# A change to a kernel

A Trainium2 kernel in raw Bass. Each change is traced through the code before it is run; then its result is given, and at the end why.

## The inputs

From the reference program:

~~~python
D_MODEL = 1024
BATCH = 1
SEQ = 256
DEPTH = 2
GRID_W = 64
CTX_LEN = 256
N_MIXERS = 4
Q_BLOCK = 128
ROPE_BASE = 10000.0
EPS = 1e-6
ADA_CHUNKS = 6
RET_HEADS = 4
RET_DK = D_MODEL // RET_HEADS
RET_DV = 2 * RET_DK
RET_CHUNK = 128
DIFF_HEADS = 8
DIFF_DH = D_MODEL // (2 * DIFF_HEADS)
DIFF_DV = 2 * DIFF_DH
NA_HEADS = 16
NA_DH = D_MODEL // NA_HEADS
NA_WIN_H = 8
NA_WIN_W = 16
MLA_HEADS = 16
MLA_Q_RANK = 256
MLA_KV_RANK = 128
MLA_NOPE = 64
MLA_ROPE = 32
MLA_V = 64
MLA_QK = MLA_NOPE + MLA_ROPE
FFN_HIDDEN = -(-8 * D_MODEL // (3 * 256)) * 256
CHUNK = 64
D_FF = 4096
LN_EPS = 1e-5
NORM_EPS = 1e-6
H_A = 4
DK_A = 128
DV_A = 128
CONV_K = 4
A_QK = H_A * DK_A
A_V = H_A * DV_A
H_B = 4
D_B = 128
B_PREV = 8
REL_CLIP = 128
B_W = H_B * D_B
H_C = 8
HKV_C = 2
G_C = H_C // HKV_C
D_C = 64
WINDOW = 128
C_PREV = WINDOW // CHUNK
C_Q = H_C * D_C
C_KV = HKV_C * D_C
N_BRANCH = 3
IN_SPLITS = (A_QK, A_QK, A_V, H_A, H_A, A_V, B_W, B_W, B_W, C_Q, C_KV, C_KV)
D_IN = sum(IN_SPLITS)
def setup_inputs(seed=0):
    out = dict(first_inputs(seed))
    for name, value in second_inputs(seed + 1).items():
        if name != "x":
            out[name + "_2"] = value
    return out
def setup_inputs(seed=0):
    import zlib
    import numpy as np
    out = dict(_drawn_inputs(seed))
    spreads = {}
    factors = {'ret_norm_g': 8.0,
     'diff_q_norm_g': 8.0,
     'diff_k_norm_g': 8.0,
     'diff_lambda': 8.0,
     'diff_subln_g': 25.116,
     'b_in_2': 8.0,
     'a_log_2': 4.779,
     'gdn_norm_g_2': 44.279,
     'rel_bias_2': 29.55,
     'sinks_2': 30.62,
     'b_gate_2': 8.0}
    for name, (base, spread) in spreads.items():
        noise = np.random.default_rng([zlib.crc32(name.encode()), seed]).standard_normal(out[name].shape)
        drawn = base * np.exp(spread * noise) if base else spread * noise
        out[name] = jnp.asarray(drawn.astype(out[name].dtype))
    for name, factor in factors.items():
        out[name] = (out[name] * factor).astype(out[name].dtype)
    return out
~~~

## The kernel

This version passes the check below. Parts that the changes do not touch are left out, as marked.

~~~python
import math
from contextlib import ExitStack
import numpy as np
import concourse.bass as bass
from concourse import mybir
F32 = mybir.dt.float32
F32R = mybir.dt.float32r
ALU = mybir.AluOpType
ACT = mybir.ActivationFunctionType
AX = mybir.AxisListType.X
P = 128
D = 1024
DC = D // P
T = 256
TT = 2 * T
CTX, LAT = slice(0, T), slice(T, TT)
EPS = 1e-6
LN_EPS = 1e-5
RET_H, RET_VB = 4, 4
FFN_B = 22
FF_B = 32
LAMBDA_INIT = 0.8 - 0.6 * math.exp(-0.3)
ALPHA = 4.0 ** 0.25
LAYERS2 = 2
# ... lines 25 to 30 stand in the diff
         ("w_out", 4, 4), ("ff2_in", 32, 32), ("ff2_out", 16, 4)]
N1 = sum(t for _, t, _ in FIRST)
G1 = sum(g for _, _, g in FIRST)
NL = sum(t for _, t, _ in LAYER)
GL = sum(g for _, _, g in LAYER)
NORMS = 4 + 3 * LAYERS2
TILES = N1 + LAYERS2 * NL + SPLIT
assert NL % 4 == 0 and GL % 2 == 0 and G1 % 2 == 0 and TILES % 4 == 0
# ... lines 39 to 45 left out
C_ADAB, C_RETG, C_DQG, C_DKG, C_SUB, C_COND = 0, 96, 112, 113, 114, 115
NCOL1 = 131
C_LN = [(0, 8), (16, 24), (32, 40)]
C_BIN, C_BG, C_CONV, C_GDN = 48, 77, 101, 149
NCOL2 = 150
R_VB, R_VC, R_BETA, R_A, R_ALOG, R_DT, R_SINK = 0, 512, 640, 644, 648, 652, 656
NROW2 = 664
def build(nc, ws, xt, col1, row1, col2, row2, relb, cst, ret_cst, ret_dist, c64, out):
    KB = 1024
    base = -(-nc.sbuf_base // 64) * 64
    def at(name, shape, kb, dtype=F32):
        return nc.alloc_sbuf_tensor_at(name, shape, dtype, offset=base + int(kb * KB) // 32 * 32)
    raw = at("raw", [P, RAW, 16, P], 0)
    w_lo = at("w_lo", [P, RAW, 16, P], 0, F32R)
    w_hi = at("w_hi", [P, SPLIT, 16, P], 32, F32R)
    X = at("X", [P, DC, TT], 48)
    h_hi = at("h_hi", [P, DC, TT], 64, F32R)
    h_lo = at("h_lo", [P, DC, TT], 80, F32R)
# ... lines 64 to 70 left out
    ident, ones, ones64, rot_ret, rot_diff, swap64 = (cs[:, i, :] for i in range(6))
# ... lines 72 to 75 left out
    silu_c = at("silu_c", [P, DC, 2], 103.1)
    parts_sum = at("parts_sum", [4, 2], 103.16)
    eps_col = at("eps_col", [P, 2], 103.44)
    lgam = at("lgam", [P, 8], 103.2)
    lam = at("lam", [P, 4], 103.3)
    small = at("small", [P, 16], 103.4)
    softx = at("softx", [P, 2, 16], 103.5)
    rr = at("rr", [P, TT], 104)
# ... lines 84 to 89 stand in the diff
    DM = at("DM", [P, RET_H, 4, T], AR + 64)
    rope_r = at("rope_r", [P, 2, 2, T], AR + 80)
    dist = at("dist", [P, 4, 4, T], AR + 32)
    expd = at("expd", [P, 2, 4, T], AR + 48)
    rtmp = at("rtmp", [P, 2, 2, T], AR + 84)
    att = at("att", [P, 2, 6, T], AR + 84)
    nrm = at("nrm", [P, 2, TT], AR + 96)
    y_hi = at("y_hi", [P, 16, TT], AR + 32, F32R)
# ... lines 98 to 105 left out
    V1 = at("V1", [P, 4, D], AR + 24)
# ... lines 107 to 165 left out
    mrg = X[:, :, CTX]
    m_hi = at("m_hi", [P, DC, T], AR + 76, F32R)
    m_lo = at("m_lo", [P, DC, T], AR + 84, F32R)
    with ExitStack() as ctx:
        ps = ctx.enter_context(nc.psum_tensor("ps", [P, 8, 512], F32))
        def sem(name):
            return ctx.enter_context(nc.semaphore(name))
        raw_full = [sem(f"raw_full{s}") for s in range(RAW)]
        (hi_done, lo_done, tile_used, sums_taken, mod_ready, tables_in, params_in, layer_used,
         x_in, silu_c_ready, operand_ready, silu_ready, gate_ready) = map(sem, (
            "hi_done", "lo_done", "tile_used", "sums_taken", "mod_ready", "tables_in", "params_in",
            "layer_used", "x_in", "silu_c_ready", "operand_ready", "silu_ready", "gate_ready"))
        (mean_ready, sq_ready, square_sum, std_ready, scaled, normed, lgam_exp, lgam_one,
         lgam_ln, decays_exp, decays_ready, lgam_ready) = map(sem, (
            "mean_ready", "sq_ready", "square_sum", "std_ready", "scaled", "normed",
# ... lines 181 to 203 left out
        waits_passed, ada_turned, cond_ready, cols_in, tables_ready, consts_in = map(sem, ("waits_passed", "ada_turned", "cond_ready", "cols_in", "tables_ready", "consts_in"))
        go_copied, block_ready = map(sem, ("go_copied", "block_ready"))
# ... lines 206 to 213 left out
        def tiles(phase, layer, eng, body, first=0, count=None, per=4):
            n0, _, total = PH[phase]
            count = total - first if count is None else count
            turns = count // per
# ... lines 218 to 223 left out
            for u in range(done, count):
                body(0, u, n0 + first + u, layer * (NL // 4))
        ADA_IN_BLOCK = [2, 3, 2, 3]
        ada_before = [ADA_FIRST + 10 * h + sum(ADA_IN_BLOCK[:q]) for h in range(RET_H) for q in range(4)]
        def query_cols(q):
            return slice(T + q * P, T + q * P + P) if q < 2 else slice((q - 2) * P, (q - 1) * P)
        def group(phase, layer, g):
            return layer * GL + g + PH[phase][1]
        def after_norm_input(q, mean=None):
            if mean is None:
                phase, n = {1: ("ret_out", 4), 2: ("ffn_out0", 2), 3: ("diff_out", 4)}[q]
# ... lines 235 to 237 left out
        def raw_slot(s):
            return s % RAW
        def pair(phase, g):
            return 2 * ((PH[phase][1] + g) % 2)
        HALVES = [slice(0, 64), slice(64, P)]
# ... lines 243 to 248 left out
        def _(sp):
            sp.dma_start(cols1[:], col1).then_inc(cols_in, 16)
            for n in range(RAW):
                sp.dma_start(raw[:, n], ws[n]).then_inc(raw_full[n], 16)
            sp.dma_start(X[:], xt).then_inc(x_in, 16)
            with sp.Fori(0, TILES // 4 - 1) as i:
                for u in range(4):
                    sp.wait_ge(tile_used, i * 4 + u + 1 + SPLIT)
                    sp.dma_start(raw[:, u], ws[bass.ds(i * 4 + u + 4, 1)].rearrange("a p b c -> (a p) b c")
                                 ).then_inc(raw_full[u], 16)
            sp.wait_ge(normed, DC * NORMS)
            sp.dma_start(out, X[:, :, LAT]).then_inc(out_done, 16)
            sp.wait_ge(out_done, 16)
        @block.gpsimd
# ... lines 263 to 268 stand in the diff
            for h in range(RET_H):
                pool.wait_ge(decays_exp, 2 * h + 2)
                pool.wait_ge(dist_in, 16)
                nc.gpsimd.tensor_tensor(expd[:], expd[:], dist[:, 2:4], ALU.mult)
                pool.drain()
                nc.gpsimd.tensor_tensor(DM[:, h], expd[:, 0], expd[:, 1], ALU.add).then_inc(decays_ready, 1)
            pool.wait_ge(sums_taken, group("ffn_out0", 0, 2) + 2)
            pool.dma_start(lamv[:], row1[:, 8:264].rearrange("p (a b) -> p a b", b=64)).then_inc(lam_in, 16)
# ... lines 277 to 296 left out
        def _(pe):
# ... lines 298 to 300 left out
            def product(out_, blk, s, rhs_hi, rhs_lo, start, stop):
                mm(out_, w_hi[:, s % SPLIT, blk], rhs_hi, start=start, stop=False)
                mm(out_, w_hi[:, s % SPLIT, blk], rhs_lo, start=False, stop=False)
                return mm(out_, w_lo[:, raw_slot(s), blk], rhs_hi, start=False, stop=stop)
            def product_rows(out_, blk, s, x_hi, x_lo, start, stop):
                mm(out_, x_hi, w_hi[:, s % SPLIT, blk], start=start, stop=False)
                mm(out_, x_hi, w_lo[:, raw_slot(s), blk], start=False, stop=False)
                return mm(out_, x_lo, w_hi[:, s % SPLIT, blk], start=False, stop=stop)
            def wait_tile(s, turn):
                pe.wait_ge(lo_done, turn * 4 + s + 1)
            def wide(phase, layer, rhs_hi, rhs_lo, width, first=0, count=None, ring=False, blocks=None):
# ... lines 312 to 314 left out
                def body(i, u, s, turn):
# ... lines 316 to 319 left out
                    for mi in range(2):
                        o = ps[:, b + mi, 0:TT] if width == TT else ps[:, b, mi * T:(mi + 1) * T]
                        for c in range(DC):
                            if blocks is not None and first + u == 0 and mi == 0:
                                pe.wait_ge(block_ready, blocks + c + 1)
                                pass_wait()
                            ins = product(o, mi * DC + c, s, rhs_hi[:, c, :], rhs_lo[:, c, :], c == 0, c == DC - 1)
                    ins.then_inc(tile_used, 1)
                tiles(phase, layer, pe, body, first, count)
            def values(phase, layer, x_hi, x_lo, nblk, first, count, after=None):
                def body(i, u, s, turn):
# ... lines 331 to 333 left out
                    for kb in range(nblk):
                        o = ps[:, b + kb // 2, (kb % 2) * T:(kb % 2 + 1) * T].rearrange("p (a b) -> p a b", b=P)
                        for c in range(DC):
                            tok = slice(kb * P, kb * P + P)
                            ins = product_rows(o, slice(c, 16, DC), s, x_hi[:, c, tok], x_lo[:, c, tok],
                                               c == 0, c == DC - 1)
                    ins.then_inc(tile_used, 1)
                    if after is not None:
                        after(u)
                tiles(phase, layer, pe, body, first, count, per=4 if after is None else 16)
            def deep(phase, layer, rhs_hi, rhs_lo, width, parts, complete):
                def body(i, u, s, turn):
                    wait_tile(s, turn)
                    q = u % parts
                    if q == 0:
                        pe.wait_ge(sums_taken, group(phase, layer, i * 2 + u // parts + 1))
                    if u == parts - 1:
                        pe.wait_ge(operand_ready, complete)
                        pass_wait()
                    b = pair(phase, u // parts)
                    for mi in range(2):
                        for c in range(DC):
                            ins = product(ps[:, b + mi, 0:width], mi * DC + c, s, rhs_hi[:, q * DC + c, :],
                                          rhs_lo[:, q * DC + c, :], q == 0 and c == 0, q == parts - 1 and c == DC - 1)
                    ins.then_inc(tile_used, 1)
                tiles(phase, layer, pe, body, per=2 * parts)
            def ffn_out(phase, cols):
                width = cols.stop - cols.start
                pe.wait_ge(sums_taken, group(phase, 0, 2))
                def body(first, last):
                    def run(i, u, s, turn):
# ... lines 365 to 371 left out
                        ins.then_inc(tile_used, 1)
# ... lines 373 to 377 left out
            def norm(q, cols, mean=None):
                width = cols.stop - cols.start
                if mean is not None:
                    pe.wait_ge(sums_taken, after_norm_input(q, mean))
                    for c in range(DC):
                        ins = mm(ps[:, 4, 0:width], ones, X[:, c, cols], start=c == 0, stop=c == DC - 1)
                    ins.then_inc(mean_ready, 1)
                for c in range(DC):
                    pe.wait_ge(sq_ready, q * DC + c + 1)
                    ins = mm(ps[:, 5, 0:width], ones, SQ[:, c, 0:width], start=c == 0, stop=c == DC - 1)
                ins.then_inc(square_sum, 1)
            pe.sem_inc(tile_used, SPLIT)
            def ada_rows(t, s, turn, bank_):
                wait_tile(s, turn)
                o = ps[0:4, bank_, 0:T].rearrange("p (a b) -> p a b", b=P)
                for c in range(DC):
                    mm(o, cond4[:, c, :], w_hi[:, s % SPLIT, c:16:DC, :], start=c == 0, stop=False)
                    ins = mm(o, cond4[:, c, :], w_lo[:, raw_slot(s), c:16:DC, :], start=False, stop=c == DC - 1)
                ins.then_inc(tile_used, 1)
            def ada_turn(t, bank_):
                pe.wait_ge(ada_taken, t + 1)
                for mi in range(2):
# ... lines 400 to 418 stand in the diff
            def rotated(r):
                if r == 0:
                    pe.wait_ge(sums_taken, group("ret_qkv", 0, 8) + 2)
                elif r >= 4:
                    pe.wait_ge(rot_taken, r - 3)
                mm(ps[:, 4 + r % 4, :].rearrange("p (a b) -> p a b", b=T), rot_ret, QK[:, 2 * r:2 * r + 2, LAT],
                   start=True, stop=True).then_inc(rot_ready, 1)
            values("ret_qkv", 0, h_hi, h_lo, 4, 8, 8, after=rotated)
            pe.wait_ge(sums_taken, group("ret_qkv", 0, 16) + 2)
            pe.wait_ge(rot_taken, 8)
            def ret_scores(h, part):
                if part == 0 and h:
                    pe.wait_ge(att_decayed, h)
                for kb in range(3 * part, 3 * part + 3):
# ... lines 433 to 437 left out
                if part:
                    ins.then_inc(att_ready, 1)
            def more_ada(t):
                s = PH["ada_rest"][0] + t - ADA_FIRST
                pe.wait_ge(ada_taken, t)
                ada_rows(t, s, 0, 3)
                if t > ADA_FIRST:
                    pe.wait_ge(mod_ready, t - 1)
# ... lines 446 to 480 left out
            pe.wait_ge(mod_ready, ADA_FIRST + ADA_REST - 1)
            ada_turn(ADA_FIRST + ADA_REST - 1, 7)
            head_turned(15)
            pe.wait_ge(ho_copied, 16)
            pe.wait_ge(mod_ready, ADA_FIRST + ADA_REST)
            wide("ret_g", 0, h_hi, h_lo, TT)
            deep("ret_out", 0, y_hi, y_lo, TT, 2, 2)
            norm(1, slice(0, TT))
            wide("ffn_in0", 0, h_hi, h_lo, TT, 0, 4, blocks=DC)
            pe.wait_ge(operand_ready, 3)
            wide("ffn_in0", 0, h_hi, h_lo, TT, 4)
            pe.wait_ge(operand_ready, 4)
            ffn_out("ffn_out0", slice(0, TT))
            norm(2, slice(0, TT))
            wide("diff_in", 0, h_hi[:, :, LAT], h_lo[:, :, LAT], T, 0, 4, blocks=2 * DC)
            pe.wait_ge(operand_ready, 5)
            wide("diff_in", 0, h_hi, h_lo, TT, 4, 4)
            values("diff_in", 0, h_hi, h_lo, 4, 8, 4)
# ... lines 499 to 549 left out
            pe.wait_ge(operand_ready, 6)
# ... lines 551 to 553 left out
            pe.wait_ge(operand_ready, 7)
            wide("ffn_in1", 0, h_hi[:, :, LAT], h_lo[:, :, LAT], T, 4, ring=True)
            pe.wait_ge(operand_ready, 8)
            ffn_out("ffn_out1", slice(0, T))
            with pe.Fori(0, LAYERS2) as layer:
                def have(k):
                    pe.wait_ge(operand_ready, layer * 7 + 9 + k)
# ... lines 561 to 571 left out
                def key_value(i, u, s, turn):
# ... lines 573 to 582 left out
                    ins.then_inc(tile_used, 1)
                tiles("w_in", layer, pe, key_value, 16, 1)
                def rates(i, u, s, turn):
# ... lines 586 to 595 left out
                    ins.then_inc(tile_used, 1)
# ... lines 597 to 610 left out
                def weights():
                    turn = layer * (NL // 4)
                    for k in range(12):
                        s = PH["w_gate"][0] + k
                        b = low_bank("w_gate", k)
                        for j in range(2 * DC):
# ... lines 617 to 622 left out
                            if j == 2 * DC - 1:
                                ins.then_inc(tile_used, 1)
                            yield
                    for u in range(4):
                        s = PH["w_br"][0] + u
                        br = u // 2 + 1
                        for j in range(16):
# ... lines 630 to 638 left out
                            if j == 15:
                                ins.then_inc(tile_used, 1)
# ... lines 641 to 788 left out
                for j in range(2):
                    ins = mm(ps[:, 2 + j, :], ones, osq[:, 2 * j:2 * j + 2, :], start=True, stop=True)
                ins.then_inc(go_sum, 1)
                products(20)
                def branch(i, u, s, turn):
                    wait_tile(s, turn)
                    for half in range(2):
# ... lines 796 to 802 left out
                        ins.then_inc(tile_used if half else half_done, 1)
# ... lines 804 to 807 left out
                norm(layer * 3 + 5, LAT, (layer, 1))
# ... lines 809 to 812 left out
                norm(layer * 3 + 6, LAT, (layer, 2))
        @block.scalar
        def _(act):
            fn = nc.scalar.activation
            def split_hi(s, turn):
                act.wait_ge(raw_full[raw_slot(s)], turn * 16 + 16 * (s // 4 + 1))
                act.wait_ge(tile_used, turn * 4 + s + 1)
                nc.scalar.copy(w_hi[:, s % SPLIT], raw[:, raw_slot(s)]).then_inc(hi_done, 1)
            def only_split(phase, layer, first=0, count=None, per=4):
                tiles(phase, layer, act, lambda i, u, s, turn: split_hi(s + SPLIT, turn), first, count, per)
            def logs_and_exps():
                nc.scalar.preload_act_table_set("natural_log_exp_and_others")
            def inverse_root(v):
                fn(v, v, ACT.Ln)
                act.drain()
                return fn(v, v, ACT.Exp, scale=-0.5)
            def norm(q, cols, gains, hi, mean=None, params=None):
                width = cols.stop - cols.start
                logs_and_exps()
                if params is not None:
                    act.wait_ge(params_in, params)
                if mean is None and q:
                    act.wait_ge(sums_taken, after_norm_input(q))
                for c in range(DC):
                    if mean is not None:
                        act.wait_ge(centred, mean * DC + c + 1)
                    fn(SQ[:, c, 0:width], X[:, c, cols], ACT.Square).then_inc(sq_ready, 1)
                act.wait_ge(square_sum, q + 1)
                j = 0 if mean is None else 1
                fn(rr[:, 0:width], ps[:, 5, 0:width], ACT.Ln, scale=1.0 / D, bias=eps_col[:, j:j + 1])
                act.drain()
                fn(rr[:, 0:width], rr[:, 0:width], ACT.Exp, scale=-0.5).then_inc(std_ready, 1)
                for c in range(DC):
                    act.wait_ge(scaled, q * DC + c + 1)
                    v = SQ[:, c, 0:width] if mean is None else X[:, c, cols]
                    for part, (gain, shift) in gains(c):
                        fn(v[:, part], v[:, part], ACT.Identity, bias=shift, scale=gain)
                    act.drain()
                    nc.scalar.copy(hi[:, c, :], v).then_inc(normed, 1)
            def ada_gains(layer, which, parts):
                def of(c):
                    return [(part, (mod[:, layer, 8 * (which + 1) + c, j:j + 1], mod[:, layer, 8 * which + c, j:j + 1]))
                            for part, j in parts]
                return of
            def ln_gains(j):
                def of(c):
                    g, b = C_LN[j]
                    return [(slice(0, T), (cols2[:, g + c:g + c + 1], cols2[:, b + c:b + c + 1]))]
                return of
            def swiglu(phase, layer, dst, width, number):
                def body(i, u, s, turn):
                    if width == T:
                        split_hi(s + SPLIT, turn)
                    b = pair(phase, u) if width == TT else bank(phase, u)
                    act.wait_ge(tile_used, turn * 4 + s + 1 + SPLIT)
                    act.wait_ge(sums_taken, group(phase, layer, i * 4 + u + 1))
                    fn(dst[:, u % 2, 0:width], ps[:, b, 0:width], ACT.Silu).then_inc(silu_ready, 1)
                    if width == TT:
                        split_hi(s + SPLIT, turn)
                tiles(phase, layer, act, body)
            both = [(CTX, 0), (LAT, 1)]
# ... lines 874 to 885 stand in the diff
            fn(small[:, 8:16], rr[:, 0:8], ACT.Ln).then_inc(lgam_ln, 1)
            def ret_decays(i, u, s, turn):
                split_hi(s + SPLIT, turn)
                h = u // 2
                if u == 1:
                    act.wait_ge(lgam_ready, 1)
                    act.wait_ge(dist_in, 16)
                if u % 2 == 1:
                    if h:
                        act.wait_ge(decays_ready, h)
                    for d in range(2):
                        fn(expd[:, d], dist[:, d], ACT.Exp, scale=lgam[:, 4 * d + h:4 * d + h + 1]
                           ).then_inc(decays_exp, 1)
            tiles("ret_qkv", 0, act, ret_decays, 0, 2 * RET_H, per=2 * RET_H)
            only_split("ret_qkv", 0, 2 * RET_H)
            logs_and_exps()
            def next_ada(t):
                split_hi(PH["ada_rest"][0] + t - ADA_FIRST + SPLIT, 0)
            def head_copy(j):
# ... lines 905 to 907 left out
                nc.scalar.copy(to, ps[:, 2, :].rearrange("p (x y c) -> p x y c", x=2, y=2)).then_inc(ho_copied, 1)
            for j in range(16):
# ... lines 910 to 913 left out
                fn(rstd, softx[:, j % 2, 7:8], ACT.Ln, bias=eps_col[:, 0:1])
                act.drain()
                fn(rstd, rstd, ACT.Exp, scale=-0.5).then_inc(ho_std, 1)
# ... lines 917 to 921 left out
            def gate_silu(i, u, s, turn):
                b = pair("ret_g", u)
                act.wait_ge(tile_used, turn * 4 + s + 1 + SPLIT)
                act.wait_ge(sums_taken, group("ret_g", 0, i * 4 + u + 2))
                fn(gs[:], ps[:, b:b + 2, :], ACT.Silu).then_inc(silu_ready, 1)
                split_hi(s + SPLIT, turn)
            tiles("ret_g", 0, act, gate_silu)
            only_split("ret_out", 0)
            act.wait_ge(mod_scaled, 2)
            norm(1, slice(0, TT), ada_gains(0, 3, both), h_hi)
            swiglu("ffn_in0", 0, fs, TT, 8)
            only_split("ffn_out0", 0, 0, 11)
            norm(2, slice(0, TT), ada_gains(1, 0, both), h_hi)
            only_split("diff_in", 0)
            logs_and_exps()
            act.wait_ge(lam_dot, 1)
            fn(lam[:, 0:2], lam[:, 0:2], ACT.Exp).then_inc(lam_exp, 1)
            act.wait_ge(qk_in, 1)
            for j in range(3):
                fn(SQ1[:, 4 * j:4 * j + 4], QK1[:, 4 * j:4 * j + 4], ACT.Square).then_inc(qk_sq, 1)
            for j in range(3):
                act.wait_ge(qk_sums_taken, 4 * j + 4)
                fn(R1[:, 4 * j:4 * j + 4], R1[:, 4 * j:4 * j + 4], ACT.Ln)
            act.drain()
            for j in range(3):
                fn(R1[:, 4 * j:4 * j + 4], R1[:, 4 * j:4 * j + 4], ACT.Exp, scale=-0.5).then_inc(qk_std, 1)
            def diff_copy(r):
# ... lines 949 to 952 left out
                nc.scalar.copy(PT1[:, h % 2, :, qb * P:qb * P + P], ps[:, r % 2, :].rearrange("p (a b) -> p a b", b=P)
                               ).then_inc(s_copied, 1)
            for r in range(16):
                act.wait_ge(s_max, r + 1)
                for m in range(2):
                    ins = fn(E1[:, r % 2, m], ps[:, 4 + 2 * (r % 2) + m, :], ACT.Exp, bias=softx[:, r % 2, 2 + m:3 + m],
                             scale=0.125, accum_out=softx[:, r % 2, 4 + m:5 + m])
# ... lines 960 to 964 left out
            fn(SO1[:], O1[:], ACT.Square).then_inc(so_sq, 1)
            act.wait_ge(so_var, 1)
            inverse_root(RO1[:]).then_inc(so_std, 1)
            only_split("diff_out", 0)
            norm(3, LAT, ada_gains(1, 3, [(slice(0, T), 1)]), h_hi[:, :, LAT])
            swiglu("ffn_in1", 0, fs, T, 30)
            only_split("ffn_out1", 0, 0, 11)
            with act.Fori(0, LAYERS2) as layer:
# ... lines 973 to 975 left out
                def in_split(i, u, s, turn):
                    split_hi(s + SPLIT, turn)
                    if u == 9:
                        act.wait_ge(za_in, layer + 1)
                        fn(za[:], za[:], ACT.Silu).then_inc(za_ready, 1)
                    elif u == 14:
# ... lines 982 to 984 left out
                        fn(NSQ[:], CV[:, 0:8], ACT.Square).then_inc(n_sq, 1)
                tiles("w_in", layer, act, in_split, per=32)
                act.wait_ge(conv_v, layer + 1)
                fn(CV[:, 8:12], CV[:, 8:12], ACT.Silu).then_inc(conv_silu, 1)
# ... lines 989 to 992 left out
                def gate_out(k, function):
                    s = PH["w_gate"][0] + k
                    b = low_bank("w_gate", k)
                    act.wait_ge(tile_used, weight_turn * 4 + s + 1 + SPLIT)
                    act.wait_ge(sums_taken, group("w_gate", layer, k + 2))
                    for mi in range(2):
                        blk = (2 * k + 8 + mi) % 24
                        ins = fn(gate[:, blk, :], ps[:, b, mi * T:mi * T + T], function,
                                 bias=cols2[:, C_BG + blk:C_BG + blk + 1])
# ... lines 1002 to 1010 left out
                for r in range(12):
                    act.wait_ge(b_max, layer * 12 + r + 1)
                    for qb in range(2):
                        ins = fn(TT2[:, r % 2, qb], TT2[:, r % 2, qb], ACT.Exp, bias=softx[:, r % 2, 2 + qb:3 + qb],
                                 scale=1.0 if r < 4 else 0.125, accum_out=softx[:, r % 2, 4 + qb:5 + qb])
# ... lines 1016 to 1020 left out
                    if r == 1:
                        act.wait_ge(g_lin, layer + 1)
                        fn(bt[:, 2], bt[:, 2], ACT.Exp)
                        fn(bt[:, 3, 0:4], rows2[:, R_ALOG:R_ALOG + 4], ACT.Exp).then_inc(g_exp, 1)
                    elif r == 3:
                        act.wait_ge(g_mid, layer + 1)
                        fn(bt[:, 5], bt[:, 4], ACT.Ln)
                        fn(bt[:, 0], bt[:, 0], ACT.Exp, scale=-1.0).then_inc(g_ln, 1)
# ... lines 1029 to 1038 left out
                fn(gsuf[:], gsuf[:], ACT.Exp).then_inc(gd_exp, 1)
                act.wait_ge(gd_kk, layer + 1)
                fn(gcb[:], ps[:, 2:4, :].rearrange("p b (a c) -> p (b a) c", c=CH), ACT.Exp)
                act.wait_ge(gd_diff, layer + 1)
                fn(DT[:], DT[:], ACT.Exp).then_inc(gd_decay, 1)
                gate_out(7, ACT.Identity)
                next_split(7)
                act.drain()
                fn(gate[:, 8:16], gate[:, 8:16], ACT.Sigmoid)
                fn(gate[:, 16:24], gate[:, 16:24], ACT.Sigmoid).then_inc(gates_ready, 1)
# ... lines 1049 to 1051 left out
                logs_and_exps()
# ... lines 1053 to 1055 left out
                fn(osq[:], oraw[:], ACT.Square).then_inc(go_sq, 1)
# ... lines 1057 to 1060 left out
                only_split("w_br", layer, 4)
                only_split("w_out", layer)
                norm(layer * 3 + 5, LAT, ln_gains(1), l_hi, layer * 3 + 1)
                swiglu("ff2_in", layer, gs2, T, 84)
                only_split("ff2_out", layer)
                norm(layer * 3 + 6, LAT, ln_gains(2), l_hi, layer * 3 + 2)
        @block.vector
        def _(dve):
            tt, ts, stt, copy = (nc.vector.tensor_tensor, nc.vector.tensor_scalar, nc.vector.scalar_tensor_tensor,
                                 nc.vector.tensor_copy)
            def split_lo(s, turn):
                dve.wait_ge(hi_done, turn * 4 + s + 1)
                tt(w_lo[:, raw_slot(s)], raw[:, raw_slot(s)], w_hi[:, s % SPLIT].bitcast(F32), ALU.subtract
                   ).then_inc(lo_done, 1)
            def each(phase, layer, take, first=0, count=None, per=4, split_first=False):
                def body(i, u, s, turn):
                    if split_first:
                        split_lo(s + SPLIT, turn)
                    dve.wait_ge(tile_used, turn * 4 + s + 1 + SPLIT)
                    take(i, u)
                    if not split_first:
                        split_lo(s + SPLIT, turn)
                tiles(phase, layer, dve, body, first, count, per)
            def halves(hi, lo, src):
                copy(hi, src)
                dve.drain()
                return tt(lo, src, hi.bitcast(F32), ALU.subtract)
            def norm(q, cols, hi, lo, mean=None):
                width = cols.stop - cols.start
                r = rr[:, 0:width]
                if mean is not None:
                    dve.wait_ge(mean_ready, mean + 1)
                    ts(r, ps[:, 4, 0:width], 1.0 / D, None, ALU.mult)
                    dve.drain()
                    for c in range(DC):
                        tt(X[:, c, cols], X[:, c, cols], r, ALU.subtract).then_inc(centred, 1)
                    dve.drain()
                dve.wait_ge(std_ready, q + 1)
                for c in range(DC):
                    v = SQ[:, c, 0:width] if mean is None else X[:, c, cols]
                    tt(v, X[:, c, cols], r, ALU.mult).then_inc(scaled, 1)
                v = SQ[:, :, 0:width] if mean is None else X[:, :, cols]
                for c in range(DC):
                    dve.wait_ge(normed, q * DC + c + 1)
                    ins = tt(lo[:, c, :], v[:, c, :], hi[:, c, :].bitcast(F32), ALU.subtract)
                    ins.then_inc(block_ready, 1)
                dve.drain()
                copy(small[:, 15:16], small[:, 14:15]).then_inc(operand_ready, 1)
            def swiglu(phase, layer, gates, prods, hi, lo, width, number):
# ... lines 1110 to 1117 left out
                           ).then_inc(sums_taken, 1)
                each(phase, layer, take, split_first=width == T)
                dve.drain()
                copy(small[:, 15:16], small[:, 14:15]).then_inc(operand_ready, 1)
            dve.sem_inc(sums_taken, 2)
            dve.sem_inc(layer_used, 1)
            nc.vector.memset(small[:], 0.0)
            nc.vector.memset(eps_col[:, 0:1], EPS)
# ... lines 1126 to 1140 stand in the diff
            def one_more(*chunks):
                dve.drain()
                for l, w in chunks:
# ... lines 1144 to 1158 stand in the diff
            dve.wait_ge(lgam_exp, 1)
            ts(rr[:, 0:8], small[:, 0:8], 1.0, None, ALU.add).then_inc(lgam_one, 1)
            dve.wait_ge(lgam_ln, 1)
            ts(rr[:, 8:16], rr[:, 0:8], -1.0, 1e-30, ALU.add, ALU.max)
            dve.drain()
            nc.vector.reciprocal(rr[:, 8:16], rr[:, 8:16])
            dve.drain()
            tt(rr[:, 8:16], rr[:, 8:16], small[:, 0:8], ALU.mult)
            dve.drain()
            tt(small[:, 8:16], small[:, 8:16], rr[:, 8:16], ALU.mult)
            dve.drain()
            stt(lgam[:], lgam[:], 0.0, small[:, 8:16], ALU.min, ALU.subtract).then_inc(lgam_ready, 1)
            def take_qk(i, u):
                b = pair("ret_qkv", u)
                copy(QK[:, bass.ds(i * 8 + 2 * u, 2), :], ps[:, b:b + 2, :]).then_inc(sums_taken, 1)
            def take_v(i, u):
                b = pair("ret_qkv", u)
                dst = V[:, bass.ds(i * 2 + u // 2, 1), :, (u % 2) * T:(u % 2 + 1) * T]
                copy(dst.rearrange("p a b c -> p (a b) c"), ps[:, b:b + 2, :].rearrange("p b (a c) -> p (b a) c", c=T)
# ... lines 1178 to 1199 left out
            def next_ada(t):
                dve.wait_ge(tile_used, PH["ada_rest"][0] + t - ADA_FIRST + 1 + SPLIT)
                ada_copy(t, 3)
                if t > ADA_FIRST:
                    ada_add(t - 1, 7)
                split_lo(PH["ada_rest"][0] + t - ADA_FIRST + SPLIT, 0)
            decays(0)
            for j in range(16):
# ... lines 1208 to 1224 left out
                ts(nrm[:, j % 2], ps[:, j % 2, :], sx[:, 6:7], sx[:, 8:9], ALU.subtract, ALU.mult).then_inc(ho_normed, 1)
                if q % 2:
                    next_ada(t + 2)
            ada_add(ADA_FIRST + ADA_REST - 1, 7)
            one_more((0, 4), (1, 1), (1, 4))
# ... lines 1230 to 1242 left out
            copy(small[:, 15:16], small[:, 14:15]).then_inc(operand_ready, 1)
# ... lines 1244 to 1248 left out
            both = [(CTX, CTX, 0), (LAT, LAT, 1)]
# ... lines 1250 to 1284 left out
            copy(small[:, 15:16], small[:, 14:15]).then_inc(qk_in, 1)
# ... lines 1286 to 1290 left out
            for j in range(3):
                some, gain = slice(4 * j, 4 * j + 4), C_DKG if j else C_DQG
# ... lines 1293 to 1321 left out
            def diff_out_head(h):
                dve.wait_ge(so_ready, h + 1)
                copy(O1[:, h, :], ps[:, 2 + h % 2, 0:T]).then_inc(so_taken, 1)
# ... lines 1325 to 1341 left out
            halves(d_hi[:], d_lo[:], O1[:]).then_inc(operand_ready, 1)
# ... lines 1343 to 1352 left out
            for c in range(DC):
                copy(l_hi[:, c, :], X[:, c, LAT])
                dve.drain()
                tt(l_lo[:, c, :], X[:, c, LAT], l_hi[:, c, :].bitcast(F32), ALU.subtract).then_inc(block_ready, 1)
            dve.drain()
            copy(small[:, 15:16], small[:, 14:15]).then_inc(operand_ready, 1)
            with dve.Fori(0, LAYERS2) as layer:
# ... lines 1360 to 1395 left out
                def take_in(i, u):
# ... lines 1397 to 1416 left out
                    elif u == 16:
                        ts(kc[:, 0, :], ps[:, b, 0:T], cols2[:, C_BIN + 28:C_BIN + 29], None, ALU.add)
                        vv = ps[:, b, T:TT].rearrange("p (a c) -> p a c", c=P)
                        bias = rows2[:, R_VC:R_VC + P].unsqueeze(1).to_broadcast([P, 2, P])
# ... lines 1421 to 1427 left out
                    if u == 7:
                        dve.drain()
                        copy(small[:, 15:16], small[:, 14:15]).then_inc(za_in, 1)
                    elif u == 16:
                        dve.drain()
                        copy(small[:, 15:16], small[:, 14:15]).then_inc(kc_in, 1)
# ... lines 1434 to 1439 left out
                copy(small[:, 15:16], small[:, 14:15]).then_inc(ba_in, 1)
# ... lines 1441 to 1444 left out
                copy(kc[:, 1, :], ps[:, 2, 0:T]).then_inc(kswap_taken, 1)
# ... lines 1446 to 1558 left out
                copy(gsuf[:], ps[:, 4, 8:16]).then_inc(gd_taken, 1)
# ... lines 1560 to 1576 left out
                def part(t, g):
# ... lines 1578 to 1605 left out
                def early_branch(k):
# ... lines 1607 to 1611 left out
                    else:
                        dve.wait_ge(tile_used, layer * NL + PH["w_br"][0] + k // 2 + 1 + SPLIT)
                    branch_half(k)
                for lv in range(1, 6):
                    for g in range(2):
                        dve.wait_ge(inv_p, layer * 12 + lv * 2 + g + 1)
                        copy(part(Pm, g), sums_part(4 + 3 * g)).then_inc(inv_pc, 1)
# ... lines 1619 to 1631 left out
                    for g in range(2):
# ... lines 1633 to 1637 left out
                        else:
                            tt(TU[:, g, 1], TU[:, g, 1], sums_part(5 + g, T), ALU.subtract).then_inc(inv_next, 1)
# ... lines 1640 to 1644 left out
                copy(wT[:], ps[:, 4:6, :].rearrange("p b (a c) -> p (b a) c", c=CH)).then_inc(uw_taken, 1)
                dve.drain()
                next_split(11)
                for n in range(4):
# ... lines 1649 to 1653 left out
                    else:
                        copy(vnew[:, 0], u_n).then_inc(sc_v, 1)
# ... lines 1656 to 1669 left out
                copy(oraw[:], ps[:, 5:7, :].rearrange("p b (a c) -> p (b a) c", c=T)).then_inc(go_copied, 1)
# ... lines 1671 to 1683 left out
                halves(o_hi[:, 0:4, :], o_lo[:, 0:4, :], oA[:]).then_inc(operand_ready, 1)
# ... lines 1685 to 1687 left out
                def last_branch(i, u):
                    for k in (8 + 2 * u, 9 + 2 * u):
                        if k % 2 == 0:
                            dve.wait_ge(half_done, layer * 6 + k // 2 + 1)
                        else:
                            dve.wait_ge(tile_used, layer * NL + PH["w_br"][0] + k // 2 + 1 + SPLIT)
# ... lines 1694 to 1696 left out
                    if u == 1:
                        ins.then_inc(operand_ready, 1)
                tiles("w_br", layer, dve, lambda i, u, s, turn: (last_branch(i, u), split_lo(s + SPLIT, turn)), 4, 2)
                add_mix = scaled_sum("w_out", False, 1.0)
                each("w_out", layer, lambda i, u: add_mix(slice(2 * u, 2 * u + 2), bank("w_out", u)), per=8)
                dve.drain()
                norm(layer * 3 + 5, LAT, l_hi[:], l_lo[:], layer * 3 + 1)
# ... lines 1704 to 1706 left out
                norm(layer * 3 + 6, LAT, l_hi[:], l_lo[:], layer * 3 + 2)
                dve.drain()
                copy(small[:, 15:16], small[:, 14:15]).then_inc(layer_used, 1)
def blocks1024(w):
    return w.reshape(8, P, -1, 2, P).transpose(2, 1, 3, 0, 4).reshape(-1, P, 16, P)
def pairs1024(a, b):
    both = np.stack([a.reshape(8, P, -1, P), b.reshape(8, P, -1, P)], 0)
    return both.transpose(3, 2, 0, 1, 4).reshape(-1, P, 16, P)
def deep_blocks(w):
    return w.reshape(-1, 8, P, 4, 2, P).transpose(3, 0, 2, 4, 1, 5).reshape(-1, P, 16, P)
# ... lines 1717 to 1724 left out
def constants():
    i = np.arange(P)
    ident = np.eye(P)
    ones = np.ones((P, P))
# ... lines 1729 to 1751 left out
    cst = np.concatenate([ident, ones, ones64, partner(P), partner(32), swap, np.cos(ang), np.sin(ang),
# ... lines 1753 to 1771 left out
    c64 = np.concatenate([np.tile(np.concatenate(masks, 1), (2, 1)), same & (i[:, None] <= i[None]),
                          same & (i[:, None] > i[None])], 1).astype(np.float32)
    return cst, rope, dist, c64
def kernel(**inp):
    import concourse.bacc as bacc
    from concourse.bass_utils import run_bass_kernel_spmd
    a = {k: np.asarray(v) for k, v in inp.items()}
    f32 = np.float32
# ... lines 1780 to 1786 stand in the diff
    parts += ffn(0)
    parts += [blocks1024(a["diff_w_in"][0]), blocks1024(a["diff_w_out"][0])]
    parts += ffn(1)
    hid = FF_B * P
    for l in range(LAYERS2):
        for k in ("1", "2"):
            if k == "2":
                w = a["w_in_2"][l]
                small = np.zeros((D, 2 * P), f32)
                small[:, 0:8] = w[:, 1536:1544]
                parts.append(blocks1024(np.concatenate([w[:, :1536], w[:, 1544:], small], 1)))
                gates = blocks1024(a["w_gate_2"][l])
                parts += [gates[4:], gates[:4]]
                parts += [branch_blocks(a[f"w_br_{x}_2"][l]) for x in "bca"]
                parts.append(blocks1024(a["w_out_2"][l]))
            w = a[f"w_ff{k}_in_2"][l]
            parts.append(pairs1024(w[:, :hid], w[:, hid:]))
            parts.append(deep_blocks(a[f"w_ff{k}_out_2"][l]))
    parts.append(np.zeros((SPLIT, P, 16, P), f32))
    ws = np.concatenate(parts)
# ... lines 1807 to 1840 left out
    return got.transpose(1, 0, 2).reshape(D, T).T[None]
~~~

## The check

Each version is built for the chip and then run in the instruction-level simulator with its race detector on. The run must end, and the outputs must be finite and agree with the reference within bounds. A version can fail by a data race, a semaphore race, a deadlock, NaN or inf, wrong values, a read of memory that it has not written, or a refusal by the build. The simulator fills memory that was never written with NaN and refuses most reads of bytes that still belong to an earlier tile. The race detector takes semaphore waits and drains, with what follows from them, as order. Queue order serves between TensorE's matmuls and transposes, except in the row-tile case below; on another engine it does not order a compute instruction's write after an earlier compute instruction's read, whatever the distance. It also counts as data races, when nothing orders them, two engines on one PSUM bank and 32-partition quadrant, reads included; two matmuls from different row tiles of one tiling mode into one bank and quadrant; and two Pool instructions in which different Q7 cores both read or both write the same 16 partitions, the cores being counted from each operand's start partition. A wait on an engine's compute instruction covers its earlier compute instructions. Most reads of SBUF or PSUM bytes last written under another tensor's name are refused, padding included.

## Change 1, to the kernel above

~~~diff
--- before.py
+++ after.py
@@ -25,6 +25,7 @@
 CH = 64
 RAW, SPLIT = 4, 2
 ADA_FIRST, ADA_REST = 8, 40
+ADA_RAW = (0, 1, 6)
 FIRST = [("ada", ADA_FIRST, 0), ("ret_qkv", 16, 16), ("ada_rest", ADA_REST, 0), ("ret_g", 8, 8), ("ret_out", 8, 4), ("ffn_in0", 22, 22), ("ffn_out0", 11, 2),
          ("diff_in", 12, 12), ("diff_out", 4, 4), ("ffn_in1", 22, 22), ("ffn_out1", 11, 2)]
 LAYER = [("ff1_in", 32, 32), ("ff1_out", 16, 4), ("w_in", 18, 18), ("w_gate", 12, 12), ("w_br", 6, 12),
@@ -84,6 +85,8 @@
     ada_row = at("ada_row", [4, 2, T], 104)
     AR = 106
     cond4 = at("cond4", [P, DC, 4], 103.65, F32R)
+    cond_raw = at("cond_raw", [P, DC, 4], 103.8)
+    root0 = at("root0", [P, TT], AR + 16)
     SQ = at("SQ", [P, DC, TT], AR)
     QK = at("QK", [P, 16, TT], AR)
     V = at("V", [P, RET_H, 4, TT], AR + 32)
@@ -263,6 +266,7 @@
         def _(pool):
             pool.dma_start(cs[:], cst[:, 0:768].rearrange("p (a b) -> p a b", b=P)).then_inc(consts_in, 16)
             pool.dma_start(lgam[:], row1[:, 0:8]).then_inc(logit_in, 16)
+            pool.wait_ge(tile_used, ADA_FIRST - 1 + SPLIT)
             pool.dma_start(dist[:], ret_dist).then_inc(dist_in, 16)
             pool.dma_start(rope_r[:], ret_cst).then_inc(tables_in, 16)
             pool.dma_start(rope_d[:], cst[:, 768:1280].rearrange("p (a b) -> p a b", b=T)).then_inc(tables_in, 16)
@@ -400,19 +404,32 @@
                     ins = mm(ps[:, bank_, 2 * mi:2 * mi + 2], ada_row[:, t % 2, mi * P:mi * P + P],
                              parts_sum[:], start=True, stop=True)
                 ins.then_inc(ada_turned, 1)
+            def ada_rows_raw(t, bank_):
+                pe.wait_ge(raw_full[raw_slot(t)], 16 * (t // RAW + 1))
+                o = ps[0:4, bank_, 0:T].rearrange("p (a b) -> p a b", b=P)
+                for c in range(DC):
+                    ins = mm(o, cond_raw[:, c, :], raw[:, raw_slot(t), c:16:DC, :], start=c == 0, stop=c == DC - 1)
+                ins.then_inc(tile_used, 1)
             pe.wait_ge(cond_ready, 1)
             for t in range(ADA_FIRST):
+                if t == 4:
+                    pe.wait_ge(consts_in, 16)
+                    for c in range(DC):
+                        pe.wait_ge(sq_ready, c + 1)
+                        ins = mm(ps[:, 5, :], ones, SQ[:, c, :], start=c == 0, stop=c == DC - 1)
+                    ins.then_inc(square_sum, 1)
                 if t >= 2:
                     pe.wait_ge(ada_taken, t - 1)
-                ada_rows(t, t, 0, 4 + t % 2)
+                if t in ADA_RAW:
+                    ada_rows_raw(t, 3 + t % 2)
+                else:
+                    ada_rows(t, t, 0, 3 + t % 2)
                 if t == 1:
                     pe.wait_ge(tables_ready, 1)
                 if t:
                     ada_turn(t - 1, 6 + (t - 1) % 2)
             ada_turn(ADA_FIRST - 1, 7)
-            pe.wait_ge(consts_in, 16)
             pe.wait_ge(mod_ready, ADA_FIRST)
-            norm(0, slice(0, TT))
             wide("ret_qkv", 0, h_hi, h_lo, TT, 0, 4, blocks=0)
             pe.wait_ge(operand_ready, 1)
             wide("ret_qkv", 0, h_hi, h_lo, TT, 4, 4)
@@ -874,12 +891,34 @@
             act.wait_ge(cols_in, 16)
             fn(silu_c[:], cols1[:, C_COND:C_COND + 16].rearrange("p (a b) -> p a b", b=2), ACT.Silu
                ).then_inc(silu_c_ready, 1)
-            split_hi(0, 0)
-            split_hi(1, 0)
-            only_split("ada", 0)
+            def ada_hi(t, used, count):
+                act.wait_ge(raw_full[raw_slot(t)], 16 * (t // RAW + 1))
+                if used:
+                    act.wait_ge(tile_used, used + SPLIT)
+                nc.scalar.copy(w_hi[:, t % SPLIT], raw[:, raw_slot(t)]).then_inc(hi_done, count)
+            ada_hi(2, 0, 3)
+            ada_hi(3, 0, 1)
+            logs_and_exps()
             act.wait_ge(x_in, 16)
+            for c in range(DC):
+                fn(SQ[:, c, :], X[:, c, :], ACT.Square).then_inc(sq_ready, 1)
+            ada_hi(4, 3, 1)
+            ada_hi(5, 4, 1)
+            act.wait_ge(square_sum, 1)
+            fn(root0[:], ps[:, 5, :], ACT.Ln, scale=1.0 / D, bias=eps_col[:, 0:1])
+            act.drain()
+            fn(root0[:], root0[:], ACT.Exp, scale=-0.5).then_inc(std_ready, 1)
+            ada_hi(7, 6, 2)
+            ada_hi(8, 7, 1)
+            ada_hi(9, 8, 1)
             act.wait_ge(mod_scaled, 1)
-            norm(0, slice(0, TT), ada_gains(0, 0, both), h_hi)
+            act.wait_ge(mod_ready, ADA_FIRST)
+            for c in range(DC):
+                act.wait_ge(scaled, c + 1)
+                for part, (gain, shift) in ada_gains(0, 0, both)(c):
+                    fn(SQ[:, c, part], SQ[:, c, part], ACT.Identity, bias=shift, scale=gain)
+                act.drain()
+                nc.scalar.copy(h_hi[:, c, :], SQ[:, c, :]).then_inc(normed, 1)
             act.wait_ge(lgam_abs, 1)
             fn(small[:, 0:8], small[:, 0:8], ACT.Exp).then_inc(lgam_exp, 1)
             act.wait_ge(lgam_one, 1)
@@ -1126,15 +1165,16 @@
             nc.vector.memset(eps_col[:, 1:2], LN_EPS)
             dve.drain()
             dve.wait_ge(silu_c_ready, 1)
+            nc.vector.memset(cond_raw[:, :, 2:4], 0.0)
+            copy(cond_raw[:, :, 0:2], silu_c[:])
             halves(cond4[:, :, 0:2], cond4[:, :, 2:4], silu_c[:]).then_inc(cond_ready, 1)
-            split_lo(0, 0)
-            split_lo(1, 0)
             dve.wait_ge(consts_in, 16)
             tt(parts_sum[:], ident[0:4, 0:2], ident[0:4, 2:4], ALU.add).then_inc(tables_ready, 1)
             def ada_copy(t, bank_):
                 copy(ada_row[:, t % 2], ps[0:4, bank_, 0:T]).then_inc(ada_taken, 1)
             def ada_add(t, bank_):
                 dve.wait_ge(ada_turned, t + 1)
+                t = (t + 4) % 8 if t < ADA_FIRST else t
                 tt(mod[:].rearrange("p l c v -> p (l c) v")[:, 2 * t:2 * t + 2, :],
                    ps[:, bank_, 0:4].rearrange("p (a b) -> p a b", b=2),
                    cols1[:, 2 * t:2 * t + 2].unsqueeze(2).to_broadcast([P, 2, 2]), ALU.add).then_inc(mod_ready, 1)
@@ -1144,15 +1184,29 @@
                     ins = ts(mod[:, l, 8 * w:8 * w + 8, :], mod[:, l, 8 * w:8 * w + 8, :], 1.0, None, ALU.add)
                 ins.then_inc(mod_scaled, 1)
             for t in range(ADA_FIRST):
+                if t in (4, 5, 7):
+                    split_lo(t, 0)
                 dve.wait_ge(tile_used, t + 1 + SPLIT)
-                ada_copy(t, 4 + t % 2)
+                ada_copy(t, 3 + t % 2)
                 if t:
                     ada_add(t - 1, 6 + (t - 1) % 2)
-                split_lo(t + SPLIT, 0)
+                if t < 2:
+                    split_lo(t + 2, 0)
+                if t == 4:
+                    one_more((0, 1))
+                if t == 5:
+                    dve.wait_ge(x_in, 16)
+                    dve.wait_ge(std_ready, 1)
+                    for c in range(DC):
+                        tt(SQ[:, c, :], X[:, c, :], root0[:], ALU.mult).then_inc(scaled, 1)
             ada_add(ADA_FIRST - 1, 7)
-            one_more((0, 1))
-            dve.wait_ge(x_in, 16)
-            norm(0, slice(0, TT), h_hi[:], h_lo[:])
+            split_lo(ADA_FIRST, 0)
+            split_lo(ADA_FIRST + 1, 0)
+            for c in range(DC):
+                dve.wait_ge(normed, c + 1)
+                tt(h_lo[:, c, :], SQ[:, c, :], h_hi[:, c, :].bitcast(F32), ALU.subtract).then_inc(block_ready, 1)
+            dve.drain()
+            copy(small[:, 15:16], small[:, 14:15]).then_inc(operand_ready, 1)
             dve.drain()
             dve.wait_ge(logit_in, 16)
             stt(small[:, 0:8], lgam[:], -1.0, lgam[:], ALU.mult, ALU.min).then_inc(lgam_abs, 1)
@@ -1780,7 +1834,7 @@
     ada = np.concatenate([blocks1024(a["ada_w"][l]) for l in range(2)])
     ret_out = a["ret_w_out"][0].reshape(RET_H, 2, 2, P, D).transpose(1, 0, 2, 3, 4).reshape(-1, D)
     ret = blocks1024(a["ret_w_in"][0])
-    parts = [ada[:ADA_FIRST], ret[:16], ada[ADA_FIRST:], ret[16:], deep_blocks(ret_out)]
+    parts = [ada[4:8], ada[0:4], ret[:16], ada[ADA_FIRST:], ret[16:], deep_blocks(ret_out)]
     fh = FFN_B * P
     def ffn(l):
         return [pairs1024(a["ffn_w_in"][l][:, :fh], a["ffn_w_in"][l][:, fh:]), ffn_out_blocks(a["ffn_w_out"][l])]
~~~

### Trace

Step 1. The hunks, in order.
- Constants: `ADA_RAW = (0, 1, 6)`.
- Buffers: `cond_raw` at 103.8 KiB and `root0` at AR+16.
- Pool: the queue waits `tile_used` >= 9 before the `dist` and rope loads.
- PE: adds `ada_rows_raw`; ada banks become 3 and 4; the first norm's sum into bank 5 moves to t == 4; `norm(0)` goes.
- ACT: `split_hi(0)`, `split_hi(1)` and `only_split("ada", 0)` become `ada_hi` calls with hand counts on `hi_done`; the norm is opened out into pieces.
- DVE setup: fills `cond_raw`; drops `split_lo(0, 0)` and `split_lo(1, 0)`; `ada_add` remaps t for the first 8.
- DVE loop: splits only chosen tiles and opens out the norm.
- Host: ada weights ordered 4..7, then 0..3.

Step 2. Do the new buffers overlap a live one? `cond4` starts at 103.65 KiB = 106137, rounded down to 106112, and has 128 bytes, so it ends at 106240. `cond_raw` starts at 106291, rounded to 106272, and ends at 106400. `rr` and `ada_row` start at 106496. No overlap. `root0` covers AR+16 to AR+18, past the 16 KiB of `SQ`. QK covers it, but QK is written only from the later ret_qkv phase on. Closed.

Step 3. Are the operands of `ada_rows_raw` legal and written? `cond_raw[:, :, 2:4]` is set by memset, `[:, :, 0:2]` by `copy(...)`, both on DVE ahead of `halves(...).then_inc(cond_ready, 1)`. PE has `pe.wait_ge(cond_ready, 1)`, which covers the earlier DVE writes. Both operands are F32, as in `mm(ps[:, 4, 0:width], ones, X[...])`, where X is F32. The stationary operand is [128, 4], the moving one [128, 2, 128], the output [4, 256] in one bank. `parts_sum` adds rows j and j+2; rows 2 and 3 are zero here. The read of `raw` is under the name the DMA wrote, after `raw_full` >= 16 (32 for tile 6).

Step 4. The `hi_done` count. `split_lo(s)` waits for `hi_done` >= s+1.
- `ada_hi(2, 0, 3)` brings it to 3, and `ada_hi(3, 0, 1)` to 4.
- Tiles 4 and 5 bring 5 and 6.
- `ada_hi(7, 6, 2)` brings 8, and tiles 8 and 9 bring 9 and 10.
So the tiles not split (0, 1, 6) are paid for by the counts 3 and 2. This semaphore agrees with every `split_lo`.

Step 5. Does `lo_done` get the same payment? The PE side is unchanged: `wait_tile` does `pe.wait_ge(lo_done, turn * 4 + s + 1)`. The DVE side is also unchanged: `split_lo` ends in `.then_inc(lo_done, 1)` with no count argument. In the version before, `split_lo(0, 0)` and `split_lo(1, 0)` gave 1 and 2, so tile s was met at exactly s+1 from a start of zero. The change removes these two calls, and the diff holds no `sem_inc(lo_done, ...)`. The DVE setup lines printed contain `dve.sem_inc(sums_taken, 2)` and `dve.sem_inc(layer_used, 1)` only.

Step 6. The first trips by hand, with `lo_done` = 0 and `tile_used` = 2 after `pe.sem_inc(tile_used, SPLIT)`.
- PE t=0: raw product into bank 3; `tile_used` = 3.
- DVE t=0: waits `tile_used` >= 3, `ada_copy(0, 3)`, so `ada_taken` = 1; then `split_lo(2, 0)` waits `hi_done` >= 3 and sets `lo_done` = 1.
- PE t=1: raw product into bank 4; `tile_used` = 4; waits `tables_ready`; `ada_turn(0, 6)` waits `ada_taken` >= 1 and sets `ada_turned` = 1.
- DVE t=1: waits `tile_used` >= 4, copies, `ada_taken` = 2; `ada_add(0, 6)` passes; `split_lo(3, 0)` sets `lo_done` = 2.
- PE t=2: `ada_taken` >= 1 holds. Tile 2 is not in `ADA_RAW`, so `ada_rows(2, 2, 0, 3)` calls `wait_tile(2, 0)`, which asks for `lo_done` >= 3. The value is 2 at most.
- DVE t=2: `dve.wait_ge(tile_used, 5)`, which only tile 2 on PE can bring. The next `split_lo` is at t=4, behind this wait.
Neither wait can be met: PE waits on DVE and DVE on PE.

Step 7. Could another place raise `lo_done`? Among printed lines only `split_lo` does, and only DVE calls it. Some PE and Pool lines are left out, but in the passing code an additional early increment would let `wait_tile` pass before its tile was split, and the old count was exact without one. The whole DVE prologue up to the loop is printed, and PE runs from `pe.sem_inc(tile_used, SPLIT)` to the loop through printed definitions and waits. Nothing pays the missing 2.

Step 8. The other engines at the stall. ACT does the squares, then `ada_hi(4, 3, 1)` waits `tile_used` >= 5 and stops. Pool stops at `tile_used` >= 9. SP refills slots 0 and 1 with tiles 4 and 5, then waits `tile_used` >= 5. All queue behind PE tile 2, so no engine frees the cycle.

Step 9. Does a race or refusal come before the stall? Slot 0 is refilled only after `tile_used` >= 3, which is tile 0's own increment after its reads. ACT reads `raw` slots 2 and 3, and DVE overwrites them as `w_lo` after `hi_done`. Bank 3 is written by PE for t=0 and read by DVE after `tile_used`; the next write to bank 3 waits `ada_taken` >= 1. Bank 6 is read after `ada_turned`. `SQ` is written by ACT with no other user yet. `dist` and the rope tables are held back. Nothing here is unordered.

Step 10. The remaining changes. The remap `(t + 4) % 8` matches the host order `ada[4:8], ada[0:4]`: position 0 holds block 4. After position 3, blocks 4 to 7 (chunk 1, scale) are done and `one_more((0, 1))` at t == 4 follows `ada_add(3, ...)`. The logic is consistent but, past `ada_add(0, 6)`, is never reached. With the stall passed, tile 7 would want 8 and find 5, the same shortfall grown to 3.

Step 11. Weighing. The forecast is a hang at tile 2 of the ada phase, on every schedule: `wait_tile(2, 0)` needs `lo_done` >= 3, while only two splits can happen before tile 2 is done. No other fault was found ahead of it.

Verdict before the run: it deadlocks (chance of passing: 3 in 100).

### Result

The version deadlocked.

~~~text
DeadlockException: Deadlock detected!
simulate(): machine quiescent with 48 timeline(s) still parked — deadlock:
  core 0 I-11356: parked on SemWait { wait: SyncWait { sync_type: semaphore, id: 106, ant_name: Some("tile_used"), wait_mode: sem_ge_imm, wait_value: Some(5), wait_reg: None }, receive_overhead_ns: 8 }
  core 0 I-13319: parked on SemWait { wait: SyncWait { sync_type: semaphore, id: 106, ant_name: Some("tile_used"), wait_mode: sem_ge_imm, wait_value: Some(5), wait_reg: None }, receive_overhead_ns: 7 }
  core 0 I-16423: parked on SemWait { wait: SyncWait { sync_type: semaphore, id: 106, ant_name: Some("tile_used"), wait_mode: sem_ge_reg, wait_value: None, wait_reg: Some("SP_tmp_186") }, receive_overhead_ns: 0 }
  core 0 I-219: parked on SemWait { wait: SyncWait { sync_type: semaphore, id: 106, ant_name: Some("tile_used"), wait_mode: sem_ge_imm, wait_value: Some(9), wait_reg: None }, receive_overhead_ns: 8 }
[cut]
~~~

## Trying a fix

Steps 5 and 6 found this. The printed waits of `tile_used` >= 5 are those that only PE tile 2 can satisfy, and the 9 is Pool's. The message is cut before any `lo_done` line. The repair must pay `lo_done` for unsplit tiles 0 and 1, and for tile 6, step 10's shortfall.

~~~diff
--- before.py
+++ after.py
@@ -1108,8 +1108,8 @@
             tt, ts, stt, copy = (nc.vector.tensor_tensor, nc.vector.tensor_scalar, nc.vector.scalar_tensor_tensor,
                                  nc.vector.tensor_copy)
-            def split_lo(s, turn):
+            def split_lo(s, turn, paid=1):
                 dve.wait_ge(hi_done, turn * 4 + s + 1)
                 tt(w_lo[:, raw_slot(s)], raw[:, raw_slot(s)], w_hi[:, s % SPLIT].bitcast(F32), ALU.subtract
-                   ).then_inc(lo_done, 1)
+                   ).then_inc(lo_done, paid)
             def each(phase, layer, take, first=0, count=None, per=4, split_first=False):
                 def body(i, u, s, turn):
@@ -1186,5 +1186,5 @@
             for t in range(ADA_FIRST):
                 if t in (4, 5, 7):
-                    split_lo(t, 0)
+                    split_lo(t, 0, 2 if t == 7 else 1)
                 dve.wait_ge(tile_used, t + 1 + SPLIT)
                 ada_copy(t, 3 + t % 2)
@@ -1192,5 +1192,5 @@
                     ada_add(t - 1, 6 + (t - 1) % 2)
                 if t < 2:
-                    split_lo(t + 2, 0)
+                    split_lo(t + 2, 0, 1 if t else 3)
                 if t == 4:
                     one_more((0, 1))
~~~

Tiles 2, 3, 4, 5, 7, 8 and 9 now bring `lo_done` to 3, 4, 5, 6, 8, 9 and 10, exactly what each `wait_tile` asks, and never before that tile's split. Later phases keep their old counts. The opened norm, banks 3 to 5 and slot reuse trace as ordered, and no second wait cycle appears through `std_ready`. The remaining risk is in left-out lines and in code that the stall kept from running. Chance of passing: 87 in 100.

The patched version passed the check.

The run confirms that the stall is gone and that no race, refusal or wrong value shows behind it. It does not test the opened norm, the bank changes or the Pool wait alone, and the patched version was not run on a chip. The patch cures the fault: it only changes two increments of `lo_done`, tile 2's from 1 to 3 and tile 7's from 1 to 2, adds no wait, and gives up nothing of the change. No other printed place needs mending.

## Why change 1 failed

The rule that decides the case is that a `wait_ge` passes only once the semaphore has reached its value; it comes from the code and the message. Before the change every tile was split, so each paid its own 1 on `lo_done`. A chip would hang too (not run): the Trainium skill's page on debugging hangs names unsatisfiable semaphore waits as a cause.

The trace in hindsight. The forecast of a hang was right, and steps 5 and 6 decided it. Step 8 agrees with the message: two waits stand at an immediate 5, as ACT's and DVE's would, and one at 9, as Pool's would. SP's wait is shown with a register and no value, so its 5 comes from the code alone. Step 10's tally holds too: splits of 2, 3, 4, 5 and 7 give 5 where tile 7 wants 8. Step 7 rested partly on left-out PE and Pool lines; the result settles that doubt, since nothing there raised `lo_done` in time. The closings of steps 2, 3 and 9, and step 10's reading of the remap, are borne out under this check by the patched version, which keeps those lines and passed.

To carry over. When a change skips some items of a stream whose semaphores are waited on by item number, recount every semaphore of the chain: here `hi_done` was paid for the skipped tiles and `lo_done` was not.
